# A change to a kernel

A Trainium2 kernel in raw Bass. Each change is traced through the code before it is run; then its result is given, and at the end why.

## The inputs

From the reference program:

~~~python
D_MODEL = 1024
BATCH = 1
SEQ = 512
DEPTH = 2
GRID_W = 64
CTX_LEN = 256
POOL_W = 256
POOL_WINDOWS = (2, 4, 8, 16)
POOL_GROUP = POOL_W // len(POOL_WINDOWS)
CONV_W = 256
CONV_K = 31
DIFF_W = 256
DIFF_HEADS = 4
DIFF_DH = DIFF_W // (2 * DIFF_HEADS)
NA_W = 256
NA_HEADS = 4
NA_DH = NA_W // NA_HEADS
NA_ROWS = 8
NA_COLS = 16
D_MIX = POOL_W + CONV_W + DIFF_W + NA_W
D_FF = 2816
N_MOD = 9
ROPE_BASE = 10000.0
EPS = 1e-6
LN_EPS = 1e-5
Q_BLOCK = 128
NEG_INF = -1e30
OFF_POOL = 0
OFF_CONV = OFF_POOL + POOL_W
OFF_DIFF = OFF_CONV + 2 * CONV_W
OFF_NA = OFF_DIFF + 3 * DIFF_W
D_IN = OFF_NA + 3 * NA_W
kernel_name = "hybrid_parallel_mixer_dit_block"
_drawn_inputs = setup_inputs
def setup_inputs(seed: int = 0) -> dict:
    key = jax.random.key(seed)
    ks = jax.random.split(key, 23)
    nrm = lambda k, shape, s: jax.random.normal(k, shape, jnp.float32) * s
    L, D = DEPTH, D_MODEL
    return {
        'x': nrm(ks[0], (BATCH, SEQ, D), 1.0),
        'c': nrm(ks[1], (BATCH, D), 1.0),
        'ctx': nrm(ks[2], (BATCH, CTX_LEN, D), 1.0),
        'c_ctx': nrm(ks[3], (D,), 1.0),
        'w_mod': nrm(ks[4], (L, D, N_MOD * D), 0.5 * D ** -0.5),
        'b_mod': nrm(ks[5], (L, N_MOD * D), 0.02),
        'g_norm': 1.0 + nrm(ks[6], (L, 3, D), 0.1),
        'ffn_in': nrm(ks[7], (L, 2, D, 2 * D_FF), D ** -0.5),
        'ffn_out': nrm(ks[8], (L, 2, D_FF, D), D_FF ** -0.5),
        'w_in': nrm(ks[9], (L, D, D_IN), D ** -0.5),
        'w_out': nrm(ks[10], (L, D_MIX, D), D_MIX ** -0.5),
        'pool_w': nrm(ks[11], (L, len(POOL_WINDOWS), POOL_GROUP, POOL_GROUP), POOL_GROUP ** -0.5),
        'pool_scale': 1.0 + nrm(ks[12], (L, POOL_W), 0.1),
        'conv_dw': nrm(ks[13], (L, CONV_K, CONV_W), CONV_K ** -0.5),
        'conv_dw_b': nrm(ks[14], (L, CONV_W), 0.02),
        'conv_ln_g': 1.0 + nrm(ks[15], (L, CONV_W), 0.1),
        'conv_ln_b': nrm(ks[16], (L, CONV_W), 0.02),
        'conv_pw': nrm(ks[17], (L, CONV_W, CONV_W), CONV_W ** -0.5),
        'conv_pw_b': nrm(ks[18], (L, CONV_W), 0.02),
        'diff_lambda': nrm(ks[19], (L, 4, DIFF_DH), 0.1),
        'diff_subln_g': 1.0 + nrm(ks[20], (L, 2 * DIFF_DH), 0.1),
        'na_rpb': nrm(ks[21], (L, NA_HEADS, 2 * NA_ROWS - 1, 2 * NA_COLS - 1), 0.1),
        'g_final': 1.0 + nrm(ks[22], (D,), 0.1),
    }
def setup_inputs(seed=0):
    import zlib
    import numpy as np
    out = dict(_drawn_inputs(seed))
    spreads = {}
    factors = {'pool_scale': 2.944,
     'conv_dw_b': 8.0,
     'conv_ln_g': 3.703,
     'conv_ln_b': 23.158,
     'conv_pw_b': 8.0,
     'diff_lambda': 5.851,
     'diff_subln_g': 3.66,
     'na_rpb': 45.157}
    for name, (base, spread) in spreads.items():
        noise = np.random.default_rng([zlib.crc32(name.encode()), seed]).standard_normal(out[name].shape)
        drawn = base * np.exp(spread * noise) if base else spread * noise
        out[name] = jnp.asarray(drawn.astype(out[name].dtype))
    for name, factor in factors.items():
        out[name] = (out[name] * factor).astype(out[name].dtype)
    return out
~~~

## The kernel

This version passes the check below. Parts that the changes do not touch are left out, as marked.

~~~python
import math
import numpy as np
import concourse.bass as bass
from concourse import mybir
F32 = mybir.dt.float32
F32R = mybir.dt.float32r
ALU = mybir.AluOpType
ACT = mybir.ActivationFunctionType
AX_X = mybir.AxisListType.X
P = 128
D = 1024
LAYERS = 2
LAT = 512
CTX = 256
TOK = LAT + CTX
# ... lines 16 to 20 left out
GRID_W = 64
GRID_H = LAT // GRID_W
NA_COLS = 16
RPB_R = 15
# ... lines 25 to 27 left out
W = 256
WC = W // P
HEADS = 4
DH = 64
DIFF_DH = 32
# ... lines 33 to 37 left out
CONV_A, CONV_G, POOL_U, DIFF_Q, DIFF_K, DIFF_V, NA_Q, NA_K, NA_V = range(0, 18, 2)
Z_UNITS = 18
MIX_ORDER = (0, 1, 2, 3, 6, 7, 4, 5)
Z_COLUMNS = [W, 2 * W, 0, 3 * W, 4 * W, 5 * W, 6 * W, 7 * W, 8 * W]
MOD_COLS = 256
# ... lines 43 to 49 left out
CONV_OUT = LAT + HALO + CTX
# ... lines 51 to 58 left out
        self.name, self.layer, self.half, self.group = name, layer, half, group
# ... lines 60 to 71 left out
    for layer in range(LAYERS):
# ... lines 73 to 83 left out
def plan_mod_blocks():
    out, block = [], MOD_FIRST
    for p in PHASES:
        n = min(p.pairs - p.after_norm, MOD_ALL - block) if p.name in ("up", "down") else 0
        out.append((block, n))
# ... lines 89 to 91 left out
def segments(p, mods):
    end = mods + p.after_norm
    out = [(0, 1, mods > 0 and not p.after_norm)]
    if end >= p.pairs - 1:
        out.append((1, p.pairs - 1, True))
    elif end > 1:
        out += [(1, end, True), (end, p.pairs - 1, False)]
    else:
        out.append((1, p.pairs - 1, False))
# ... lines 101 to 122 stand in the diff
    return [(0, 1, LAT), (1, 2, LAT), (2, DIFF_K // 2, LAT), (DIFF_K // 2, NA_Q // 2, TOK),
            (NA_Q // 2, NA_K // 2, LAT), (NA_K // 2, NA_V // 2, TOK), (NA_V // 2, Z_UNITS // 2, TOK)]
SEMAPHORES = [
# ... lines 126 to 131 left out
    "rope_tables", "rope_step", "rope_done", "lam_in", "lam_exp", "lam_step", "lam_ready",
    "zeros", "conv_u", "conv_acc", "conv_mean", "conv_cent", "conv_sq", "conv_var", "conv_sqrt",
    "conv_rstd", "conv_norm", "conv_act", "conv_pw", "conv_out",
# ... lines 135 to 141 left out
        self.engine, self.sems, self.n = engine, sems, {}
    def wait(self, name, more=1):
        self.n[name] = self.n.get(name, 0) + more
        self.engine.wait_ge(self.sems[name], self.n[name])
# ... lines 146 to 150 left out
def trunk(nc, xT, cond, w_mod, b_mod, gains, g_final, w_up, w_down, w_in, w_out, pool_w, conv_pw,
          conv_vec, conv_taps, lam_in, subln, rpb, consts, rope, pool_inv, masks, out):
    sems = {name: nc.alloc_semaphore(name) for name in SEMAPHORES}
    cursor = [((nc.sbuf_base + 31) // 32) * 32]
    def place(name, shape, dtype=F32, at=None):
        size = 4 * int(np.prod(shape[1:]))
        at = (at + 31) // 32 * 32 if at is not None else None
        if at is None:
            at = cursor[0]
            cursor[0] = at + (size + 31) // 32 * 32
        return nc.alloc_sbuf_tensor_at(name, shape, dtype, offset=at)
# ... lines 162 to 165 left out
    at_mod = cursor[0]
# ... lines 167 to 187 left out
    backward = place("backward", [P, P])
# ... lines 189 to 217 left out
    chunk = 4 * TOK
    at_probs1 = at_y + 12 * chunk
    v_sb = place("v_sb", [P, TOK // P, 2 * W], at=at_y + 4 * chunk)
    e_sb = place("e_sb", [P, 4, TOK], at=at_y + 8 * chunk)
    probs_t = [place(f"probs_t{b}", [P, TOK // P, LAT], at=at) for b, at in enumerate((at_y, at_probs1))]
# ... lines 223 to 225 left out
    ctx_probs = [place(f"ctx_probs{b}", [P, CTX // P, CTX], at=at_h + 4 * (1 + 2 * b) * TOK) for b in range(2)]
    at_free = at_h + 4 * Z_UNITS * TOK
    conv_u = place("conv_u", [P, WC, CONV_LEN], at=at_free)
# ... lines 229 to 235 stand in the diff
    places = [(at_mod, at_mod + chunk, at_h + DIFF_V * chunk, at_h + (DIFF_V + 1) * chunk),
              (at_sq, at_sq + chunk, at_rstd, at_ssq),
              (at_h + DIFF_Q * chunk, at_h + NA_K * chunk, at_h + (NA_K + 1) * chunk, at_h + DIFF_K * chunk)]
    places.append(places[1])
    stacks = [[place(f"stack{h}{i}", [P, TOK], F32R, at=at) for i, at in enumerate(tiles)] for h, tiles in enumerate(places)]
    mixed = [z[:, POOL_U, :], z[:, POOL_U + 1, :], z[:, 0, :], z[:, 2, :],
             z[:, DIFF_V, :], z[:, DIFF_V + 1, :], z[:, NA_Q, :], z[:, NA_Q + 1, :]]
    ps = nc.alloc_psum_tensor("ps", [P, 8 * 512], F32)
    slot = [ps[:, 0:1024], ps[:, 1024:2048]]
    turn = ps[:, 2048:3072]
    outs = ps[:, 3072:4096]
    mod_ps = outs[:, 0:2 * MOD_COLS // QUAD]
    mod_turn = outs[:, 2 * MOD_COLS:4 * MOD_COLS].rearrange("p (t c) -> p t c", t=2)
# ... lines 249 to 251 left out
    def spans(tokens):
        return ((0, LAT), (LAT, TOK)) if tokens == TOK else ((0, LAT),)
# ... lines 254 to 267 left out
    def next_norm(p):
# ... lines 269 to 272 left out
        return (p.layer + 1, 0) if p.layer + 1 < LAYERS else None
# ... lines 274 to 282 left out
        return next(p.first // 2 for p in PHASES if p.layer == layer and p.name == name)
    def scores_before(layer):
        return sum(2 * len(attention_steps(n < LAYERS - 1)) for n in range(layer))
# ... lines 286 to 292 stand in the diff
        @block.sync
        def _(sp):
            def load(dst, src, name="inputs"):
# ... lines 296 to 303 left out
            load(backward[:, :], consts[2])
# ... lines 305 to 319 left out
            def stack_heads(layer):
                scored = scores_before(layer)
                per_head = diff_scores(layer) // HEADS
# ... lines 323 to 329 left out
                        sp.wait_ge(sems["scores"], scored + na_scores(layer))
# ... lines 331 to 333 left out
                        sp.wait_ge(sems["scores"], scored + na_scores(layer) + 2 * per_head)
# ... lines 335 to 362 left out
        def _(pool):
# ... lines 364 to 371 left out
            def mixer(layer, mods_before):
# ... lines 373 to 390 left out
                for c, inv in enumerate((act_buf, hid_buf)):
# ... lines 392 to 407 left out
                    for g, buf in enumerate(halves):
                        rows = slice(DH * g, DH * g + DH)
# ... lines 410 to 415 left out
                def load_band(h):
                    for s in range(2):
                        first = RPB_PAD + ((layer * HEADS + h) * RPB_R + 1 - s) * RPB_C + RPB_C // 2 - (GRID_W - 1)
                        src = bass.AP(rpb.tensor, first, [[1, GRID_W], [RPB_C, RPB_R - 1], [1, GRID_W]])
                        pool.dma_start(bands[h][GRID_W * s:GRID_W * s + GRID_W, :, :], src).then_inc(sems["band_raw"], 16)
                def mask_band(h, row):
                    if row == 1:
                        t.wait("band_step")
                    m = mask[:, row:row + 1, :].to_broadcast([P, RPB_R - 1, GRID_W])
                    pool.tensor_tensor(bands[h][:, :, :], bands[h][:, :, :], m,
                                       (ALU.mult, ALU.add)[row]).then_inc(sems[("band_step", "band_ready")[row]], 1)
                for h in range(HEADS - 1):
                    load_band(h)
                t.wait("band_raw", 16 * 2 * (HEADS - 1))
                for h in range(HEADS - 1):
                    for row in range(2):
                        mask_band(h, row)
                def qk_low(n_split, c):
                    pool.wait_ge(sems["qk_hi"], 4 * layer + n_split + 1)
# ... lines 435 to 454 stand in the diff
                    factor = nrsum[:, e - 1:e] if kind == "diff" else rsum[:, e:e + 1]
                    factor = factor.to_broadcast([P, keys.stop - keys.start])
                    pool.tensor_tensor(e_sb[:, e, keys], e_sb[:, e, keys], factor, ALU.mult).then_inc(sems["half_scaled"], 1)
            def normalize(tokens):
                a, b, _ = halves(tokens)[1]
                norms[0] += 1
                pool.wait_ge(sems["rstd"], 2 * norms[0])
                for m in range(DC):
                    if m >= 2:
                        pool.wait_ge(sems["affine"], 2 * DC * (norms[0] - 1) + DC + m - 1)
                    pool.tensor_tensor(sq[m % 2][:, a:b], x[:, m, a:b], rstd[:, a:b], ALU.mult).then_inc(sems["normed1"], 1)
# ... lines 466 to 469 left out
            for n_phase, (p, (b0, n)) in enumerate(zip(PHASES, MOD_PLAN)):
                if p.name == "mix_in":
                    mixer(p.layer, b0)
                    pool.wait_ge(sems["rope_done"], p.layer + 1)
# ... lines 474 to 485 left out
        def _(act):
# ... lines 487 to 617 left out
            def mixer(layer):
                with_ctx = layer < LAYERS - 1
# ... lines 620 to 622 left out
                def copy_values(k):
                    act.wait_ge(sems["v_turned"], layer * (TOK // P) + k + 1)
                    act.activation(v_sb[:, k, :], turn[:, 0:512], ACT.Copy).then_inc(sems["v_ready0"], 1)
# ... lines 626 to 633 left out
                def conv_root_and_pool():
                    t.wait("conv_var")
                    act.activation(rstd[:, 0:n], outs[:, 0:n], ACT.Sqrt, bias=eps_t[:, 1:2], scale=1.0 / W).then_inc(sems["conv_sqrt"], 1)
                    for c in range(WC):
                        t.wait("pool_mm")
                        act.activation(z[:, POOL_U + c, 0:n], (turn, outs)[c][:, 0:n], ACT.Identity,
# ... lines 640 to 643 left out
                        act.activation(sq[c][:, 0:n], sq[c][:, 0:n], ACT.Silu, bias=cvecs[:, layer, 2, c:c + 1],
                                       scale=cvecs[:, layer, 1, c:c + 1]).then_inc(sems["conv_act"], 1)
                def conv_bias(c):
# ... lines 647 to 653 stand in the diff
                head = [0]
# ... lines 655 to 661 stand in the diff
                    keys = slice(LAT, TOK) if ctx else slice(0, TOK)
                    t.wait("neg_max")
                    if k >= 2:
                        before = step_tiles[k - 3] if k >= 3 else tiles0
                        act.wait_ge(sems["turned"], before + min(s + 1, len(steps[k - 2][2])))
# ... lines 667 to 678 stand in the diff
                    else:
                        act.activation(probs_t[hn][:, :, P * q:P * q + P],
                                       turn[:, 0:TOK].rearrange("p (k q) -> p k q", q=P), ACT.Copy).then_inc(sems["probs_t"], 1)
                for k in range(len(steps) + 3):
                    turned = steps[k - 2] if 2 <= k < len(steps) + 2 else None
                    for s in range(2):
                        if k < len(steps):
                            exponentials(k, s)
# ... lines 687 to 693 stand in the diff
                            conv_silu()
                    if k < len(steps):
                        step_tiles.append((step_tiles[-1] if step_tiles else tiles0) + len(steps[k][2]))
                    if k == 0:
                        conv_squares()
# ... lines 699 to 709 stand in the diff
                        qk_hi_part(3)
                    if k == norm_at:
                        t.wait("head_sum")
                        act.activation(hid_buf[:, 0:n], turn[:, 0:n], ACT.Sqrt, bias=eps_t[:, 0:1], scale=1.0 / DH).then_inc(sems["head_sqrt"], 1)
                    if k == copy_at and copy_chunk != MIX_ORDER[-1]:
                        copy_out(copy_chunk)
                        if copy_chunk < 6:
                            t.wait("head_out")
                            act.activation(act_buf[:, 0:n], mixed[copy_chunk][:, 0:n], ACT.Square).then_inc(sems["head_sq"], 1)
                            norm_at = k + 1
                        else:
# ... lines 721 to 732 stand in the diff
                        t.wait("head_out")
                        act.activation(act_buf[:, 0:n], mixed[copy_chunk][:, 0:n], ACT.Square).then_inc(sems["head_sq"], 1)
                    if n_made == DC - 2:
                        t.wait("head_sum")
                        act.activation(hid_buf[:, 0:n], turn[:, 0:n], ACT.Sqrt, bias=eps_t[:, 0:1], scale=1.0 / DH).then_inc(sems["head_sqrt"], 1)
                    if n_made == DC - 1:
                        t.wait("head_norm", n // CTX)
# ... lines 740 to 755 left out
        def _(dve):
# ... lines 757 to 955 left out
            def mix_in(p):
# ... lines 957 to 975 left out
                def rope(chunk, table):
# ... lines 977 to 983 left out
                    dve.tensor_tensor(part, sq[1][:, 0:LAT], sq[0][:, 0:LAT], ALU.add).then_inc(sems["rope_step"], 1)
# ... lines 985 to 989 left out
                for u in range(Z_UNITS):
                    split_lo(p, u // 2, u % 2, p.kc if u < Z_UNITS - 2 else p.next_kc)
                    if u == 3:
                        copied(2)
                        copied(3)
                        for c in range(WC):
                            for kind, (a, b) in kinds(TOK if with_ctx else LAT):
                                at = a + HALO * (kind + 1)
                                dve.tensor_tensor(conv_u[:, c, at:at + b - a], z[:, CONV_A + c, a:b],
                                                  z[:, CONV_G + c, a:b], ALU.mult).then_inc(sems["conv_u"], 1)
                        t.wait("conv_u", WC * (1 + with_ctx))
                    if u >= 3:
                        convolve(6)
                    if u == 13:
# ... lines 1004 to 1006 left out
                        for c in range(WC):
                            rope(DIFF_Q + c, 0)
                            if with_ctx:
                                dve.tensor_scalar(z[:, DIFF_Q + c, LAT:TOK], z[:, DIFF_Q + c, LAT:TOK], DIFF_DH ** -0.5, None,
                                                  ALU.mult).then_inc(sems["rope_step"], 1)
                                t.wait("rope_step")
                    if u == 14:
                        for c in range(WC):
                            rope(DIFF_K + c, 2)
# ... lines 1016 to 1031 stand in the diff
                def lam_rest():
                    t.wait("lam_exp")
                    dve.tensor_tensor(lam[:, 4:5], lam[:, 3:4], lam[:, 2:3], ALU.subtract).then_inc(sems["lam_step"], 1)
                    t.wait("lam_step")
                    dve.tensor_scalar(lam[:, 5:6], lam[:, 4:5], -lam_init(layer), None, ALU.add).then_inc(sems["lam_step"], 1)
                    dve.tensor_scalar(lam[:, 6:7], sub_g[:, layer:layer + 1], 1.0 - lam_init(layer), None, ALU.mult).then_inc(sems["lam_step"], 1)
                    t.wait("lam_step", 2)
                def copy_values(k):
                    dve.wait_ge(sems["v_turned"], layer * (TOK // P) + k + 1)
                    dve.tensor_copy(v_sb[:, k, :], turn[:, 512:1024]).then_inc(sems["v_ready1"], 1)
                def conv_center():
                    t.wait("conv_mean")
                    for c in range(WC):
                        for (a, b), at in zip(spans(n), (CONV_LAT, CONV_CTX)):
                            ins = dve.scalar_tensor_tensor(sq[c][:, a:b], outs[:, a:b], -1.0 / W, conv_acc[c][:, at], ALU.mult, ALU.add)
                        ins.then_inc(sems["conv_cent"], 1)
                def conv_normalize():
                    t.wait("conv_sqrt")
                    dve.reciprocal(rstd[:, 0:n], rstd[:, 0:n]).then_inc(sems["conv_rstd"], 1)
# ... lines 1051 to 1057 stand in the diff
                def maxima(k, s):
                    kind, h, tiles, ctx, _ = steps[k]
                    keys = slice(LAT, TOK) if ctx else slice(0, TOK)
                    e = (k % 2) * 2 + s
                    t.wait("scores")
                    dve.tensor_reduce(nmax[:, e:e + 1], slot[s][:, keys], AX_X, ALU.max,
                                      negate=True).then_inc(sems["neg_max"], 1)
                def invert_sums(k):
                    e0 = (k % 2) * 2
                    t.wait("exp", 2)
                    if k >= 2 or layer:
                        dve.wait_ge(sems["half_scaled"], scores_before(layer) // 2 + k - 1)
                    if steps[k][0] == "diff":
                        dve.reciprocal(rsum[:, e0:e0 + 2], esum[:, e0:e0 + 2]).then_inc(sems["stat"], 1)
                        t.wait("stat")
                        dve.tensor_scalar(nrsum[:, e0:e0 + 1], rsum[:, e0 + 1:e0 + 2], lam[:, 5:6], None,
                                          ALU.mult).then_inc(sems["sums_inverted"], 1)
# ... lines 1075 to 1078 left out
                def scale_probs(k):
                    kind, h, tiles, ctx, _ = steps[k]
                    keys = slice(LAT, TOK) if ctx else slice(0, TOK)
                    e0 = (k % 2) * 2
                    if kind == "diff":
                        dve.wait_ge(sems["half_scaled"], scores_before(layer) // 2 + k + 1)
                        ins = dve.scalar_tensor_tensor(e_sb[:, e0, keys], e_sb[:, e0, keys], rsum[:, e0:e0 + 1],
                                                       e_sb[:, e0 + 1, keys], ALU.mult, ALU.add)
                    else:
                        ins = dve.tensor_scalar(e_sb[:, e0, keys], e_sb[:, e0, keys], rsum[:, e0:e0 + 1], None, ALU.mult)
                    ins.then_inc(sems["probs"], 1)
                def normalize_head(m, i):
                    part = slice(CTX * i, CTX * i + CTX)
                    dve.reciprocal(hid_buf[:, part], hid_buf[:, part]).then_inc(sems["head_rstd"], 1)
                    t.wait("head_rstd")
# ... lines 1094 to 1103 stand in the diff
                        scale_probs(k - 1)
                    if k == 0:
                        copy_values(1)
                        copy_values(3)
# ... lines 1108 to 1110 left out
                    if k == conv_at - 1:
                        conv_normalize()
                    if norm_at is not None and norm_at <= k < norm_at + n // CTX:
                        if k == norm_at:
                            t.wait("head_sqrt")
                        normalize_head(norm_due, k - norm_at)
# ... lines 1117 to 1123 stand in the diff
                        for i in range(n // CTX):
                            normalize_head(m, i)
                    t.wait("y_hi")
# ... lines 1127 to 1129 left out
            def first_sums(blocks):
                for j in blocks:
                    dve.wait_ge(sems[f"mod_first{2 * j + 1}"], 16)
                    for k in range(DC):
                        for tok in range(2):
                            src, c = mod_start[:, 2 * j + 1, k, :], cact[:, tok, k:k + 1]
                            acc = mod_start_acc[:, j, tok, :]
                            if k == 0:
                                ins = dve.tensor_scalar(acc, src, c, None, ALU.mult)
                            else:
                                dve.wait_ge(sems["first_step"], MOD_STEPS * j + 2 * k + tok - 1)
                                ins = dve.scalar_tensor_tensor(acc, src, c, acc, ALU.mult, ALU.add)
                            ins.then_inc(sems["first_step"], 1)
# ... lines 1143 to 1189 left out
        def _(pe):
# ... lines 1191 to 1292 left out
            def mixer(layer):
# ... lines 1294 to 1296 left out
                def turn_values():
                    for k in range(TOK // P):
                        if k >= 2:
                            t.wait(("v_ready0", "v_ready1")[k % 2])
                        for c in range(2 * WC):
                            src = z[:, (DIFF_V, DIFF_V + 1, NA_V, NA_V + 1)[c], P * k:P * k + P]
                            mm = pe.transpose(turn[:, 512 * (k % 2) + P * c:512 * (k % 2) + P * c + P], src, ident[:, :])
                        mm.then_inc(sems["v_turned"], 1)
                        if k == 1:
                            pe.wait_ge(sems["conv_acc"], (layer + 1) * WC * CONV_K)
                            for (a, b), at in zip(spans(n), (CONV_LAT, CONV_CTX)):
                                for c in range(WC):
                                    mm = pe.matmul(outs[:, a:b], ones[:, :], conv_acc[c][:, at], start=(c == 0), stop=(c == WC - 1))
                            mm.then_inc(sems["conv_mean"], 1)
                def conv_variance_and_pool():
                    t.wait("conv_sq", WC)
                    for a, b in spans(n):
                        for c in range(WC):
                            mm = pe.matmul(outs[:, a:b], ones[:, :], (act_buf, hid_buf)[c][:, a:b], start=(c == 0), stop=(c == WC - 1))
                    mm.then_inc(sems["conv_var"], 1)
# ... lines 1317 to 1319 left out
                    for c in range(WC):
# ... lines 1321 to 1323 left out
                        for a, b in spans(n):
                            mm = pe.matmul((turn, outs)[c][:, a:b], pool_sb[:, c, :], z[:, POOL_U + c, a:b], start=True, stop=True)
                        mm.then_inc(sems["pool_mm"], 1)
                def conv_pointwise(m):
# ... lines 1328 to 1330 left out
                    else:
                        t.wait("conv_out")
                    for a, b in spans(n):
                        for c in range(WC):
# ... lines 1335 to 1370 stand in the diff
                tiles_turned = turned_before(layer)
                def transpose_probs(k, s):
                    kind, h, tiles, ctx, _ = steps[k]
                    if s == 0:
                        t.wait("probs")
                    else:
                        pe.wait_ge(sems["half_scaled"], scores_before(layer) // 2 + k + 1)
                    if tiles_turned:
                        pe.wait_ge(sems["probs_t"], tiles_turned)
                    e = (k % 2) * 2 + s
                    for n_key, key in enumerate(range(LAT // P if ctx else 0, TOK // P)):
                        mm = pe.transpose(turn[:, P * n_key:P * n_key + P], e_sb[:, e, P * key:P * key + P], ident[:, :])
                    mm.then_inc(sems["turned"], 1)
# ... lines 1384 to 1391 stand in the diff
                            if k == sqrt_at and s == 0:
# ... lines 1393 to 1398 stand in the diff
                        conv_variance_and_pool()
                    if k in (conv_at, conv_at + 1):
                        conv_pointwise(k - conv_at)
                    if k == norm_at:
                        t.wait("head_sq")
                        pe.wait_ge(sems["probs_t"], tiles_turned)
                        for a, b in spans(n):
                            mm = pe.matmul(turn[:, a:b], pairsum[:, :], act_buf[:, a:b], start=True, stop=True)
                        mm.then_inc(sems["head_sum"], 1)
                        sqrt_at = k + 1
                    if pv_from is not None and pv_from <= k < pv_from + spread[heads]:
# ... lines 1410 to 1437 stand in the diff
                t.skip("head_out")
                t.skip("exp", 2)
                pe.wait_ge(sems["exp"], t.n["exp"])
            t.wait("cond_silu")
            for b in range(0, MOD_FIRST, 2):
# ... lines 1443 to 1449 left out
                for c in range(MOD_COLS // P):
                    for k in range(DC):
                        mm = pe.matmul(mod_start_ps[:, MOD_COLS // P * b + c, :], mod_start[:, b, k, P * c:P * c + P],
                                       cact[:, :, k], start=(k == 0), stop=(k == DC - 1))
            t.wait("inputs", 16 * 11)
            for j in range(MOD_FIRST // 2):
                pe.wait_ge(sems["first_step"], MOD_STEPS * (j + 1))
                for tok in range(2):
                    for c in range(MOD_COLS // P):
                        mm = pe.matmul(mod_start_ps[:, MOD_COLS // P * (2 * j + 1) + c, tok:tok + 1],
                                       mod_start_acc[:, j, tok, P * c:P * c + P], ones[:, 0:1], start=True, stop=True)
            mm.then_inc(sems["mod_sum"], 1)
# ... lines 1462 to 1483 left out
    rows, cols = w.shape
# ... lines 1485 to 1487 left out
    backward = np.kron(np.eye(2), np.eye(GRID_W)[::-1]).astype(np.float32)
# ... lines 1489 to 1552 left out
~~~

## The check

Each version is built for the chip and then run in the instruction-level simulator with its race detector on. The run must end, and the outputs must be finite and agree with the reference within bounds. A version can fail by a data race, a semaphore race, a deadlock, NaN or inf, wrong values, a read of memory that it has not written, or a refusal by the build. The simulator fills memory that was never written with NaN and refuses most reads of bytes that still belong to an earlier tile. The race detector takes semaphore waits and drains, with what follows from them, as order. Queue order serves between TensorE's matmuls and transposes, except in the row-tile case below; on another engine it does not order a compute instruction's write after an earlier compute instruction's read, whatever the distance. It also counts as data races, when nothing orders them, two engines on one PSUM bank and 32-partition quadrant, reads included; two matmuls from different row tiles of one tiling mode into one bank and quadrant; and two Pool instructions in which different Q7 cores both read or both write the same 16 partitions, the cores being counted from each operand's start partition. A wait on an engine's compute instruction covers its earlier compute instructions. Most reads of SBUF or PSUM bytes last written under another tensor's name are refused, padding included.

## Change 1, to the kernel above

~~~diff
--- before.py
+++ after.py
@@ -101,22 +101,21 @@
     return out + [(p.pairs - 1, p.pairs, end >= p.pairs)]
 def attention_steps(with_ctx):
     out = []
-    for h in range(HEADS):
-        tiles = [((0, 1), False), ((2, 3), False)] + [((0, 1), True)] * with_ctx
-        out += [("na", h, t, c, n == len(tiles) - 1) for n, (t, c) in enumerate(tiles)]
+    for pair in range(HEADS // 2):
+        tiles = [(t, False) for t in range(LAT // P)] + [(t, True) for t in range(CTX // P)] * with_ctx
+        out += [("na", pair, (t, t), c, n == len(tiles) - 1) for n, (t, c) in enumerate(tiles)]
     for h in range(HEADS):
         tiles = [(t, False) for t in range(LAT // P)] + [(t, True) for t in range(CTX // P)] * with_ctx
         out += [("diff", h, (t,), c, n == len(tiles) - 1) for n, (t, c) in enumerate(tiles)]
     return out
-def na_steps(with_ctx):
-    return 2 + with_ctx
-def conv_step(with_ctx):
-    return na_steps(with_ctx)
+def pair_steps(with_ctx):
+    return LAT // P + with_ctx * (CTX // P)
+CONV_STEP = 4
+SPLIT_STEPS = (2, 8)
+GROUPS = HEADS // 2 + HEADS
+GROUPS_BEFORE = (0, 1, 2, 2, 3, 4)
 def value_steps(with_ctx):
-    lengths = [0] * (2 * HEADS)
-    for kind, h, *_ in attention_steps(with_ctx):
-        lengths[h + HEADS * (kind == "diff")] += 1
-    return [min(4, n) for n in lengths[1:]] + [1]
+    return [1] * (HEADS // 2) + [min(4, pair_steps(with_ctx))] * (HEADS - 1) + [1]
 def z_segments(layer):
     if layer < LAYERS - 1:
         return [(0, 1, TOK), (1, 2, TOK), (2, Z_UNITS // 2 - 1, TOK), (Z_UNITS // 2 - 1, Z_UNITS // 2, TOK)]
@@ -229,7 +228,7 @@
     pool_a = place("pool_a", [P, POOL_LEN], at=at_free + 4 * WC * CONV_LEN)
     pool_b = rstd
     bands = [place(f"band{h}", [P, RPB_R - 1, GRID_W], at=at_free + h * 4 * (RPB_R - 1) * GRID_W) for h in range(3)]
-    bands.append(place("band3", [P, RPB_R - 1, GRID_W], at=at_free))
+    bands.append(place("band3", [P, RPB_R - 1, GRID_W], at=at_mod + 2 * chunk))
     qk_lo = place("qk_lo", [P, 4, TOK], F32R, at=at_h + DIFF_Q * chunk)
     qk_hi = [place(f"qk_hi{i}", [P, TOK], F32R, at=at)
              for i, at in enumerate(at_h + (NA_V + c) * chunk for c in (0, 0, 1, 1))]
@@ -286,7 +285,7 @@
     def diff_scores(layer):
         return 2 * sum(s[0] == "diff" for s in attention_steps(layer < LAYERS - 1))
     def na_scores(layer):
-        return 2 * HEADS * na_steps(layer < LAYERS - 1)
+        return HEADS * pair_steps(layer < LAYERS - 1)
     def turned_before(layer):
         return sum(sum(len(s[2]) for s in attention_steps(n < LAYERS - 1)) for n in range(layer))
     with nc.Block() as block:
@@ -435,20 +434,18 @@
                     w = TOK if c >= WC or layer < LAYERS - 1 else LAT
                     pool.tensor_tensor(qk_lo[:, c, 0:w], z[:, DIFF_Q + c, 0:w], qk_hi[c][:, 0:w].bitcast(F32),
                                        ALU.subtract).then_inc(sems["qk_lo"], 1)
-                per_head = na_steps(layer < LAYERS - 1)
-                split_at = conv_step(layer < LAYERS - 1) + 3
+                pool.wait_ge(sems["rope_done"], layer + 1)
+                load_band(HEADS - 1)
                 for k, (kind, h, tiles, ctx, last) in enumerate(attention_steps(layer < LAYERS - 1)):
-                    if k == per_head:
-                        pool.wait_ge(sems["scores"], scores_before(layer) + 2 * per_head)
-                        load_band(HEADS - 1)
-                    elif k == per_head + 1:
+                    if k == 1:
                         t.wait("band_raw", 16 * 2)
                         mask_band(HEADS - 1, 0)
-                    elif k == per_head + 2:
+                    elif k == 2:
                         mask_band(HEADS - 1, 1)
-                    if k in (split_at, split_at + 3):
+                    if k in SPLIT_STEPS:
+                        part = SPLIT_STEPS.index(k)
                         for n_split in range(2):
-                            qk_low(2 * (k > split_at) + n_split, 2 * n_split + (k > split_at))
+                            qk_low(2 * part + n_split, 2 * n_split + part)
                     keys = slice(LAT, TOK) if ctx else slice(0, TOK)
                     e = (k % 2) * 2 + 1
                     t.wait("sums_inverted")
@@ -647,7 +644,7 @@
                     t.wait("conv_pw")
                     act.activation(z[:, 2 * c, 0:n], outs[:, 0:n], ACT.Identity,
                                    bias=cvecs[:, layer, 3, c:c + 1]).then_inc(sems["conv_out"], 1)
-                conv_at = conv_step(with_ctx)
+                conv_at = CONV_STEP
                 steps = attention_steps(with_ctx)
                 tiles0 = turned_before(layer)
                 step_tiles = []
@@ -655,7 +652,7 @@
                 copy_at, copy_chunk, norm_at = None, None, None
                 spread = value_steps(with_ctx)
                 def copy_out(c):
-                    t.wait("pv", 2)
+                    act.wait_ge(sems["pv"], layer * GROUPS + (c - 5 if c >= 6 else 2 * c - 4))
                     act.activation(mixed[c][:, 0:n], outs[:, 0:n], ACT.Copy).then_inc(sems["head_out"], 1)
                 def exponentials(k, s):
                     kind, h, tiles, ctx, _ = steps[k]
@@ -667,12 +664,13 @@
                     e = (k % 2) * 2 + s
                     act.activation(e_sb[:, e, keys], slot[s][:, keys], ACT.Exp, bias=nmax[:, e:e + 1],
                                    accum_out=esum[:, e:e + 1]).then_inc(sems["exp"], 1)
-                def copy_probs(step, q):
+                def copy_probs(step, s):
                     kind, h, tiles, ctx, last = step
-                    hn = head[0] % 2
+                    q = tiles[s]
+                    hn = s if kind == "na" else h % 2
                     t.wait("turned")
-                    if head[0] >= 2 or layer:
-                        act.wait_ge(sems["pv"], layer * 2 * HEADS + head[0] - 1)
+                    if head[0] or layer:
+                        act.wait_ge(sems["pv"], layer * GROUPS + GROUPS_BEFORE[head[0]])
                     if ctx:
                         act.activation(ctx_probs[hn][:, :, P * q:P * q + P],
                                        turn[:, 0:2 * P].rearrange("p (k q) -> p k q", q=P), ACT.Copy).then_inc(sems["probs_t"], 1)
@@ -687,7 +685,7 @@
                         if s == 0 and conv_at < k <= conv_at + 2:
                             conv_bias(k - conv_at - 1)
                         if turned and s < len(turned[2]):
-                            copy_probs(turned, turned[2][s])
+                            copy_probs(turned, s)
                         if k == 0:
                             copy_values(2 * s)
                         if s == 0 and k == conv_at:
@@ -699,11 +697,11 @@
                         copy_values(4)
                     if k == 1:
                         conv_root_and_pool()
-                    if k == conv_at + 3:
+                    if k == SPLIT_STEPS[0]:
                         act.wait_ge(sems["v_turned"], (layer + 1) * (TOK // P))
                         qk_hi_part(0)
                         qk_hi_part(2)
-                    if k == conv_at + 6:
+                    if k == SPLIT_STEPS[1]:
                         act.wait_ge(sems["stacked0"], 16 * 12 * (2 * layer + 1))
                         act.wait_ge(sems["stacked1"], 16 * 12 * (2 * layer + 1))
                         qk_hi_part(1)
@@ -721,12 +719,12 @@
                             t.skip("head_out")
                     if turned and turned[4]:
                         head[0] += 1
-                        if turned[1] % 2:
-                            copy_at, copy_chunk = k + spread[head[0] - 1], (4 if turned[0] == "diff" else 6) + turned[1] // 2
+                        if turned[0] == "na" or turned[1] % 2:
+                            copy_at, copy_chunk = k + spread[head[0] - 1], 4 + turned[1] // 2 if turned[0] == "diff" else 6 + turned[1]
                 t.wait("head_norm", n // CTX)
                 t.wait("pool_out", WC)
                 t.wait("conv_out", WC)
-                act.wait_ge(sems["pv"], (layer + 1) * 2 * HEADS - 1)
+                act.wait_ge(sems["pv"], (layer + 1) * GROUPS - 1)
                 for n_made, m in enumerate(MIX_ORDER):
                     if n_made == DC // 2:
                         copy_out(copy_chunk)
@@ -1016,16 +1014,16 @@
                     if u == 15:
                         copied(NA_Q)
                         copied(NA_Q + 1)
-                        for c in range(WC):
-                            nq = TOK if with_ctx else LAT
-                            ins = dve.tensor_scalar(z[:, NA_Q + c, 0:nq], z[:, NA_Q + c, 0:nq], DH ** -0.5, None, ALU.mult)
-                        ins.then_inc(sems["rope_done"], 1)
                         for k in range(2):
                             dve.tensor_tensor(mod_acc[:, 0, DIFF_DH * k:DIFF_DH * k + DIFF_DH], lam_rows[:, layer, 2 * k, :],
                                               lam_rows[:, layer, 2 * k + 1, :], ALU.mult).then_inc(sems["lam_step"], 1)
                         t.wait("lam_step", 2)
                         dve.tensor_reduce(lam[:, 0:2], mod_acc[:, 0, 0:2 * DIFF_DH].rearrange("p (a b) -> p a b", a=2), AX_X,
                                           ALU.add).then_inc(sems["lam_in"], 1)
+                        for c in range(WC):
+                            nq = TOK if with_ctx else LAT
+                            ins = dve.tensor_scalar(z[:, NA_Q + c, 0:nq], z[:, NA_Q + c, 0:nq], DH ** -0.5, None, ALU.mult)
+                        ins.then_inc(sems["rope_done"], 1)
             def mixer(layer):
                 with_ctx = layer < LAYERS - 1
                 n = TOK if with_ctx else LAT
@@ -1051,7 +1049,7 @@
                     t.wait("conv_rstd")
                     for c in range(WC):
                         dve.tensor_tensor(sq[c][:, 0:n], sq[c][:, 0:n], rstd[:, 0:n], ALU.mult).then_inc(sems["conv_norm"], 1)
-                conv_at = conv_step(with_ctx)
+                conv_at = CONV_STEP
                 steps = attention_steps(with_ctx)
                 norm_due = norm_at = None
                 spread = value_steps(with_ctx)
@@ -1094,10 +1092,10 @@
                     dve.scalar_tensor_tensor(mixed[m][:, part], mixed[m][:, part], lam[:, 6:7], hid_buf[:, part],
                                              ALU.mult, ALU.mult).then_inc(sems["head_norm"], 1)
                 for k in range(len(steps) + 3):
+                    if k < len(steps):
+                        maxima(k, 0)
                     if 1 <= k <= len(steps):
                         invert_sums(k - 1)
-                    if k < len(steps):
-                        maxima(k, 0)
                     if k < len(steps):
                         maxima(k, 1)
                     if 1 <= k <= len(steps):
@@ -1117,7 +1115,7 @@
                     if 2 <= k < len(steps) + 2:
                         kind, h, tiles, ctx, last = steps[k - 2]
                         if last and kind == "diff" and h == 1:
-                            norm_due, norm_at = 4, k + spread[HEADS + h] + 2
+                            norm_due, norm_at = 4, k + spread[HEADS // 2 + h] + 2
                 for m in MIX_ORDER:
                     if m == MIX_ORDER[-1]:
                         t.wait("head_sqrt")
@@ -1335,36 +1333,58 @@
                             mm = pe.matmul(outs[:, a:b], pw_sb[:, c, P * m:P * m + P], sq[c][:, a:b],
                                            start=(c == 0), stop=(c == WC - 1))
                     mm.then_inc(sems["conv_pw"], 1)
-                def scores(k, s):
-                    kind, h, tiles, ctx, _ = steps[k]
+                def slot_ready(k, s):
                     if k:
                         t.wait("exp")
                     else:
                         pe.wait_ge(sems[slot_free[s]], pairs_done)
-                    if kind == "diff":
-                        tile = tiles[0]
-                        if tile == 0 and not ctx and s == 0:
-                            pe.wait_ge(sems[f"stacked{h % 2}"], 16 * 12 * (2 * layer + h // 2 + 1))
-                    else:
-                        rows = slice(DH * (h % 2), DH * (h % 2) + DH)
-                        q, key, tile = NA_Q + h // 2, NA_K + h // 2, tiles[s]
-                    at = (LAT if ctx else 0) + P * tile
-                    band = kind == "na" and not ctx
+                def diff_scores_of(k, s):
+                    _, h, tiles, ctx, _ = steps[k]
+                    slot_ready(k, s)
+                    if tiles[0] == 0 and not ctx and s == 0:
+                        pe.wait_ge(sems[f"stacked{h % 2}"], 16 * 12 * (2 * layer + h // 2 + 1))
+                    at = (LAT if ctx else 0) + P * tiles[0]
                     for a, b in spans(TOK)[1 if ctx else 0:]:
-                        if kind == "diff":
-                            mm = pe.matmul(slot[s][:, a:b], stacks[h][s][0:3 * DIFF_DH, at:at + P],
-                                           stacks[h][2 + s][0:3 * DIFF_DH, a:b], start=True, stop=True)
-                        else:
-                            mm = pe.matmul(slot[s][:, a:b], z[rows, q, at:at + P], z[rows, key, a:b],
-                                           start=True, stop=not (band and a == 0))
-                    if band:
-                        if tile == 0:
-                            t.wait("band_ready")
-                        j = GRID_H - 2 - 2 * tile
-                        mm = pe.matmul(slot[s][:, 0:LAT], backward[:, :], bands[h][:, j:j + GRID_H, :], start=False, stop=True)
+                        mm = pe.matmul(slot[s][:, a:b], stacks[h][s][0:3 * DIFF_DH, at:at + P],
+                                       stacks[h][2 + s][0:3 * DIFF_DH, a:b], start=True, stop=True)
                     mm.then_inc(sems["scores"], 1)
+                def pair_scores(k):
+                    _, pair, tiles, ctx, _ = steps[k]
+                    for s in range(2):
+                        slot_ready(k, s)
+                    at = (LAT if ctx else 0) + P * tiles[0]
+                    for a, b in spans(TOK)[1 if ctx else 0:]:
+                        for s in range(2):
+                            rows = slice(DH * s, DH * s + DH)
+                            mm = pe.matmul(slot[s][:, a:b], z[rows, NA_Q + pair, at:at + P], z[rows, NA_K + pair, a:b],
+                                           start=True, stop=ctx or a > 0)
+                            if ctx:
+                                mm.then_inc(sems["scores"], 1)
+                def pair_band(k, s):
+                    _, pair, tiles, ctx, _ = steps[k]
+                    if ctx:
+                        return
+                    if tiles[0] == 0:
+                        t.wait("band_ready")
+                    j = GRID_H - 2 - 2 * tiles[0]
+                    pe.matmul(slot[s][:, 0:LAT], backward[:, :], bands[2 * pair + s][:, j:j + GRID_H, :], start=False,
+                              stop=True).then_inc(sems["scores"], 1)
+                def pair_values(pair):
+                    pe.wait_ge(sems["probs_t"], pv_tiles)
+                    t.wait("head_out" if heads else "conv_out")
+                    for of_ctx, keys in ((False, range(TOK // P)), (True, range(LAT // P, TOK // P) if with_ctx else ())):
+                        for key in keys:
+                            for s in range(2):
+                                col = W + DH * (2 * pair + s)
+                                if of_ctx:
+                                    mm = pe.matmul(outs[DH * s:DH * s + DH, LAT:TOK], v_sb[:, key, col:col + DH],
+                                                   ctx_probs[s][:, key - LAT // P, :], start=(key == LAT // P), stop=(key == TOK // P - 1))
+                                else:
+                                    mm = pe.matmul(outs[DH * s:DH * s + DH, 0:LAT], v_sb[:, key, col:col + DH],
+                                                   probs_t[s][:, key, :], start=(key == 0), stop=(key == TOK // P - 1))
+                    mm.then_inc(sems["pv"], 1)
                 steps = attention_steps(with_ctx)
-                conv_at = conv_step(with_ctx)
+                conv_at = CONV_STEP
                 pe.wait_ge(sems["rope_done"], layer + 1)
                 heads, norm_at, sqrt_at, pv_from = 0, None, None, None
                 spread = value_steps(with_ctx)
@@ -1384,8 +1404,12 @@
                 for k in range(len(steps) + 3):
                     turned = steps[k - 2] if 2 <= k < len(steps) + 2 else None
                     for s in range(2):
-                        if k < len(steps):
-                            scores(k, s)
+                        if k < len(steps) and steps[k][0] == "diff":
+                            diff_scores_of(k, s)
+                        elif k < len(steps):
+                            if s == 0:
+                                pair_scores(k)
+                            pair_band(k, s)
                         if turned and s < len(turned[2]):
                             if k == 2 and s == 0:
                                 t.wait("pool_out")
@@ -1393,6 +1417,10 @@
                                 t.wait("head_sqrt")
                             transpose_probs(k - 2, s)
                             tiles_turned += 1
+                        if s == 0 and pv_from == k and pv_head[0] == "na":
+                            pair_values(pv_head[1])
+                            heads += 1
+                            pv_from = None
                     if k == 0:
                         turn_values()
                     if k == 1:
@@ -1410,28 +1438,26 @@
                         kind, h = pv_head
                         if k == pv_from:
                             pe.wait_ge(sems["probs_t"], pv_tiles)
-                            if not heads:
-                                t.wait("conv_out")
-                            elif h % 2 == 0:
+                            if h % 2 == 0:
                                 t.wait("head_out")
                         rows = slice(DH * (h % 2), DH * (h % 2) + DH)
-                        col = (0 if kind == "diff" else W) + DH * h
+                        col = DH * h
                         products = [(key, False) for key in range(TOK // P)]
                         products += [(key, True) for key in range(LAT // P, TOK // P)] * with_ctx
                         share = -(-len(products) // spread[heads])
                         for key, of_ctx in products[share * (k - pv_from):share * (k - pv_from + 1)]:
                             if of_ctx:
                                 n_key = key - LAT // P
-                                mm = pe.matmul(outs[rows, LAT:TOK], v_sb[:, key, col:col + DH], ctx_probs[heads % 2][:, n_key, :],
+                                mm = pe.matmul(outs[rows, LAT:TOK], v_sb[:, key, col:col + DH], ctx_probs[h % 2][:, n_key, :],
                                                start=(n_key == 0), stop=(key == TOK // P - 1))
                             else:
-                                mm = pe.matmul(outs[rows, 0:LAT], v_sb[:, key, col:col + DH], probs_t[heads % 2][:, key, :],
+                                mm = pe.matmul(outs[rows, 0:LAT], v_sb[:, key, col:col + DH], probs_t[h % 2][:, key, :],
                                                start=(key == 0), stop=(key == TOK // P - 1))
                         if k == pv_from + spread[heads] - 1:
                             mm.then_inc(sems["pv"], 1)
                             heads += 1
                             pv_from = None
-                            if kind == "diff" and h == 1:
+                            if h == 1:
                                 norm_at = k + 1
                     if turned and turned[4]:
                         pv_head, pv_tiles, pv_from = turned[0:2], tiles_turned, k + 1
~~~

### Trace

1. Hunks in order.
 - `attention_steps`: "na" steps become one query tile for a head pair, `(t, t)`. `CONV_STEP = 4`, `SPLIT_STEPS = (2, 8)`, `GROUPS = 6`.
 - `band3` moves to `at_mod + 2 * chunk`. `na_scores` is recounted.
 - Pool: band 3 loads before the loop; masks at k = 1, 2; `qk_low` at 2 and 8.
 - ScalarE: new `pv` thresholds, `copy_probs(step, s)`, new split steps.
 - VectorE: NA_Q scaling with `rope_done` moves after the lambda reduce; `maxima(k, 0)` precedes `invert_sums(k - 1)`.
 - TensorE: `pair_scores`, `pair_band`, `pair_values`; diff values index probs by `h % 2`.

2. Counts. Layer 0 has 2 pairs × 6 = 12 NA steps; the old form had 4 × 3 = 12. Layer 1: 8 and 8. `na_scores` is 4·6 = 24 against 2·4·3 = 24, and 16 against 16. Each NA step still has two tiles, so `turned_before` keeps its total. `spread` is [1, 1, 4, 4, 4, 1], six entries for six groups.

3. Do the row tiles of `pair_scores` share a bank? Row tile s writes `slot[s]`: banks 0, 1 for s = 0 and 2, 3 for s = 1. Rows 0-63 and 64-127 never meet in a bank. `pair_band` adds with `start=False` over all 128 rows to bank 0 or 2, where its own tile's `start=True` already set the bits. The other span has `start=True` in bank 1 or 3, so it clears nothing there. Closed for accumulation. The Trainium skill says matmuls complete in program order, so the increment on the band matmul also covers both spans.

4. Score waits. TensorE waits `exp` twice before `pair_scores(k)`, as `slot_ready(k, s)` for s = 0, 1. Non-ctx increments sit on the two band matmuls; ctx has one span and one increment per s. That is two per step. `maxima(k, 0)` on a ctx step reads bank 1 while TensorE may write bank 3: no conflict.

5. Bands. `band_ready` rises in head order 0, 1, 2, 3. Pair 0, tile 0 waits for 1 and 2; pair 1 waits for 3 and 4, at k = 6 or k = 4. Pool masks head 3 at its k = 1 and 2. Band 3's load follows a full wait of 96 on `band_raw`, so the next 32 cannot be met by other loads. Pool at k = 1 needs only step 0 of the others. No cycle.

6. Who else owns `at_mod + 2 * chunk`? The band needs 14·64·4 = 3584 bytes there. The names at this address are left out, `mod_acc` probably among them. The lambda product writes and the reduce reads `mod_acc`; both now precede the scaling that increments `rope_done`, and Pool waits `rope_done` before `load_band(HEADS - 1)`. That closes the VectorE side. `stack0` tiles 0 and 1 end exactly at `at_mod + 2 * chunk`. `plan_mod_blocks` gives "mix_in" no modulation blocks, but any prefetch into this region is left out and cannot be judged.

7. Splits at k = 2. `qk_hi[0]` and `qk_hi[2]` overwrite NA_V chunks; ScalarE waits all `v_turned` first, raised in TensorE's iteration 0. Pool at k = 2 waits for `qk_hi`, issued at the end of ScalarE's iteration 2, which needs steps 0 to 2 exponentials and step 0's transposes, besides `conv_squares` and `conv_root_and_pool` ahead of it on ScalarE. Step 0's `half_scaled` is already behind Pool. No deadlock. `qk_low` pairs are (0,0), (1,2), then (2,1), (3,3), matching the `qk_hi_part` order.

8. Head 1's stacks lie on `at_sq`, `at_sq + chunk`, `at_rstd`, `at_ssq`. The convolution uses `sq` until `conv_pointwise(1)` at k = 5, while `qk_lo` is now ready near k = 2. Formerly the split at 6 or 5 came after `conv_pw`. Does the sync queue wait for the convolution by itself? The lines of `stack_heads` holding its first waits are left out. This stays open; no printed line shows a race. At k = 8 ScalarE waits for `stacked0` and `stacked1`; both splits' part 0 and the convolution are over by then, so a wait on either can be met.

9. `pair_values(0)`: layer 0's last pair-0 step is 5, turned at 7, so `pv_from` is 8; layer 1 gives 6. Layer 1, k = 6: ScalarE runs `exponentials(6, 0)`, then `conv_bias(1)`, then `copy_probs`. TensorE has issued `transpose_probs(4, 0)` before `pair_values`, so the exponential can run, `conv_out` reaches its second count, and the products follow. `copy_probs(4, 0)` then waits `pv` ≥ 6 + 1. No cycle. TensorE's `conv_out` waits total two per layer, one in `conv_pointwise(1)` and one here.

10. Probs reuse. Thresholds (0, 1, 2, 2, 3, 4): pair 1 waits for pair 0; diff 0 and diff 1 wait for pair 1; diff 2 waits for diff 0 (3); diff 3 for diff 1 (4). Each buffer's last reader is covered. `ctx_probs` follows the same rule.

11. Value output. Column tiles write partitions 0-63 and 64-127 of banks 6 and 7, different quadrants, so each `start=True` clears only its own. All weights have K = 128, so one row tile. `copy_out` thresholds: c = 6 → 1, 7 → 2, 4 → 4, 5 → 6. TensorE waits `head_out` for pair 1, diff 0 and diff 2, and skips one: four copies. `copy_out(6)` overwrites NA_Q only after pair 0's scores; pair 1 reads `NA_Q + 1`. The final wait for `pv` ≥ 6(layer+1) − 1 leaves only diff 3, in `probs_t[1]`.

12. VectorE order. Does `maxima(k, 0)` overwrite `nmax` still being read? It waits `scores`, behind TensorE's `exp` wait for k − 1, which covers step k − 2. `esum` of k − 2 was inverted in iteration k − 1, before `maxima(k, 0)` raises `neg_max`. `rsum` is rewritten after `exp(k)`, which needs `turned(k − 2)` and so `probs(k − 2)`. Scores of step k do not need the inversion of k − 1, so the swap makes no cycle.

13. Convolution at 4: `conv_normalize` at VectorE k = 3 has `conv_sqrt` from k = 1; `conv_silu` follows at ScalarE k = 4; pointwise at TensorE 4 and 5; biases at 5 and 6. All ordered by their own semaphores.

14. Weighing. No printed line yields a fault. The riskiest new access is band 3 in the modulation region, closed for VectorE by the moved `rope_done` increment and Pool's wait. What remains is possible, not shown: a data race between head 1's stacks and `sq`, or with a modulation load. The forecast is a pass.

Verdict before the run: it passes the check (chance of passing: 77 in 100).

### Result

The version passed the check.

## Why change 1 passed

A near version deadlocked:

~~~text
DeadlockException: Deadlock detected!
simulate(): machine quiescent with 58 timeline(s) still parked — deadlock:
  core 0 I-1359: parked on SemWait { wait: SyncWait { sync_type: semaphore, id: 187, ant_name: Some("sums_inverted"), wait_mode: sem_ge_imm, wait_value: Some(43), wait_reg: None }, receive_overhead_ns: 35 }
  core 0 I-15671: parked on SemWait { wait: SyncWait { sync_type: semaphore, id: 169, ant_name: Some("conv_out"), wait_mode: sem_ge_imm, wait_value: Some(4), wait_reg: None }, receive_overhead_ns: 29 }
[cut]
~~~

From that version to this one:

~~~diff
--- before.py
+++ after.py
@@ -1411,8 +1411,4 @@
                                 pair_scores(k)
                             pair_band(k, s)
-                        if s == 0 and pv_from == k and pv_head[0] == "na":
-                            pair_values(pv_head[1])
-                            heads += 1
-                            pv_from = None
                         if turned and s < len(turned[2]):
                             if k == 2 and s == 0:
@@ -1422,4 +1418,8 @@
                             transpose_probs(k - 2, s)
                             tiles_turned += 1
+                        if s == 0 and pv_from == k and pv_head[0] == "na":
+                            pair_values(pv_head[1])
+                            heads += 1
+                            pv_from = None
                     if k == 0:
                         turn_values()
~~~

The riskiest place is the new wait in `pair_values`, which sits on TensorE's in-order stream. In layer 1, pair 0 ends at step 3, is turned at k = 5, and gives `pv_from` = 6. `t.wait("head_out" if heads else "conv_out")` then wants `conv_out` at 4, two per layer, with `conv_pointwise(1)` taking the third. The fourth comes from ScalarE's `conv_bias(1)` at k = 6, issued after `exponentials(6, 0)`. That exponential waits `turned` at `before + min(s + 1, ...)`: 48 tiles from layer 0, 8 from steps 0 to 3, plus 1, so 57. Count 57 is the increment of `transpose_probs(4, 0)`.

Here `transpose_probs(k - 2, s)` stands before `pair_values`, so the count arrives. The near version had the two blocks the other way round: TensorE waited for `conv_out`, and ScalarE waited for a transpose behind that wait. The message shows `conv_out` at 4. `sums_inverted` at 43 is layer 0's 36 steps plus step 6 of layer 1 as the seventh, likely Pool, starved because step 6 never got its exponentials. The ScalarE wait lies in the cut part, so that link comes from the code. Layer 0 reaches its wait only at k = 8, after `conv_bias(1)` at k = 6. The deciding rule is in the code: a wait must not stand ahead of the instruction that its own producer needs.

The trace in hindsight. Step 9 decided it: it puts `transpose_probs(4, 0)` before `pair_values` at k = 6 of layer 1, "so the exponential can run", and the near version's deadlock confirms that this order is what matters. Step 5 says too much with "Pool at k = 1 needs only step 0 of the others": Pool's step 0 waits for `sums_inverted`, which VectorE now raises after `maxima(1, 0)`, so it also needs TensorE's first scores of step 1. Those need no band of head 3, so there is still no cycle. Step 14 ranks band 3's place as the riskiest access, while the run points to the order in step 9. Steps 6 and 8 left doubts on unprinted lines: a modulation load into band 3's region, and head 1's stacks over `sq` before `conv_pointwise(1)`. The pass settles both for the simulator's check; the chip was not run.

To carry over. When a change puts a block with its own wait into an in-order TensorE loop, follow that wait to its producer and check that everything the producer waits for is issued earlier on TensorE, in the layer with the fewest steps as well.
